# A change to a kernel

A Trainium2 kernel in raw Bass. Each change is traced through the code before it is run; then its result is given, and at the end why.

## The inputs

From the reference program:

~~~python
D_MODEL = 1024
BATCH = 1
SEQ = 128
DEPTH = 2
DEC_BATCH = 1
DEC_SEQ = 512
PAST_LEN = 128
GRID_W = 64
HEAD_DIM = 64
H_NA = 6
H_DN = 4
H_DF = 6
W_NA = H_NA * HEAD_DIM
W_DN = H_DN * HEAD_DIM
W_DF = H_DF * HEAD_DIM
DF_QK = HEAD_DIM // 2
WIN_R = 8
WIN_C = 16
QCB = 16
KCB = 32
CONV_K = 5
CHUNK = 64
Q_BLOCK = 128
D_FF = 2816
N_EXPERTS = 8
TOP_K = 2
MOE_FF = 1408
N_DENSE = (DEPTH + 1) // 2
N_MOE = DEPTH // 2
ALPHA = (2 * DEPTH) ** 0.25
BETA_INIT = (8 * DEPTH) ** -0.25
LN_EPS = 1e-5
RMS_EPS = 1e-6
ROPE_BASE = 10000.0
NEG_INF = -1e30
PROJ_SIZES = (W_NA, W_NA, W_NA, 3 * W_DN, W_DN, 2 * H_DN, 2 * H_DN, W_DF, W_DF, W_DF)
P_IN = 3 * W_NA + 4 * W_DN + 4 * H_DN + 3 * W_DF
kernel_name = 'hybrid_natten_deltanet_diffattn_step'
~~~

The reference program's inputs, by name, type and shape:

~~~text
x_prompt: float32 [1, 128, 1024]
x_sample: float32 [1, 512, 1024]
cache_na_k: float32 [1, 2, 128, 6, 64]
cache_na_v: float32 [1, 2, 128, 6, 64]
cache_df_k: float32 [1, 2, 128, 6, 64]
cache_df_v: float32 [1, 2, 128, 6, 64]
state_dn: float32 [1, 2, 2, 4, 64, 64]
c: float32 [1, 1024]
c_ctx: float32 [1024]
ada_w: float32 [2, 1024, 6144]
ada_b: float32 [2, 6144]
w_in: float32 [2, 1024, 3344]
conv_dn: float32 [2, 5, 768]
a_log_dn: float32 [2, 2, 4]
dt_bias_dn: float32 [2, 2, 4]
onorm_dn: float32 [2, 64]
rpb_na: float32 [2, 6, 15, 31]
lambda_df: float32 [2, 4, 32]
subln_df: float32 [2, 64]
w_out: float32 [2, 1024, 1024]
ln1_g: float32 [2, 1024]
ln1_b: float32 [2, 1024]
ln2_g: float32 [2, 1024]
ln2_b: float32 [2, 1024]
ffn_w_gate: float32 [1, 1024, 2816]
ffn_w_up: float32 [1, 1024, 2816]
ffn_w_down: float32 [1, 2816, 1024]
router_w: float32 [1, 1024, 8]
router_b: float32 [1, 8]
moe_w_gate: float32 [1, 8, 1024, 1408]
moe_w_up: float32 [1, 8, 1024, 1408]
moe_w_down: float32 [1, 8, 1408, 1024]
~~~

## The kernel

This version passes the check below. Parts that the changes do not touch are left out, as marked.

~~~python
import math
from contextlib import ExitStack
import numpy as np
import concourse.bass as bass
from concourse import mybir
ALU = mybir.AluOpType
ACT = mybir.ActivationFunctionType
F32 = mybir.dt.float32
U32 = mybir.dt.uint32
F32R = mybir.dt.float32r
AX = mybir.AxisListType
P = 128
# ... lines 13 to 40 left out
BANK = 512
# ... lines 42 to 50 left out
NORM_CUTS = (0, BANK, 2 * BANK, 2 * TOK)
# ... lines 52 to 87 left out
UNITS_DN = 5
JOBS = TILES * (H_NA + H_DF)
SLOTS = 6
def constants():
# ... lines 92 to 98 left out
    for m in range(NLEV):
        s = 1 << m
        low = (i // (2 * s) == j // (2 * s)) & (i // s % 2 == 1) & (j // s % 2 == 0)
        for d, mask in enumerate((low, low.T)):
# ... lines 103 to 139 left out
def build(nc, x_in, cond_in, ada_bias_in, const_in, par_in, ln_in, ada_in, feat_in, tokm_in, out_in,
          unit_in, down_in, moe_gu_in, moe_down_in, zero_in, ctx_na_k, ctx_na_v, ctx_df_k, ctx_df_v, state_in, table_in,
          y_prompt, y_sample, new_na_k, new_na_v, new_df_k, new_df_v, new_state):
    with ExitStack() as ctx:
# ... lines 144 to 150 left out
        psum = ctx.enter_context(nc.psum_tensor("psum", [P, 8 * BANK], F32))
# ... lines 152 to 164 left out
        def bank(b, lo=0, hi=BANK):
            return psum[:, b * BANK + lo:b * BANK + hi]
# ... lines 167 to 169 left out
        ident, upper, lower, ones, blocks = (keep[:, i * P:(i + 1) * P] for i in range(5))
# ... lines 171 to 201 left out
        def words(p):
            return RING_W if p < UF else DOWN_LOADS[p - UF] * BANK
# ... lines 204 to 210 left out
        first_lev = lev_all[:, 0:2 * P].rearrange("p (d j) -> p d j", d=2)
        half_lev = lev_all[:, 2 * P:LEV_W].rearrange("p (d m j) -> p d m j", d=2, m=NLEV - 1)
        A, AQ, E, AS, XX, XT = (b.rearrange("p (d h j) -> p d h j", d=2, h=4) for b in (bA, bAQ, bE, bS, bX, bXT))
# ... lines 214 to 227 left out
        rot = RL[:, 4 * D - BANK:4 * D]
# ... lines 229 to 263 left out
        def sem(name):
            return ctx.enter_context(nc.semaphore(name))
# ... lines 266 to 368 left out
        v_dn = [sem(f"vec_dn{d}") for d in range(2)]
# ... lines 370 to 389 left out
        g_dn = [sem(f"pool_dn{d}") for d in range(2)]
# ... lines 391 to 431 left out
        tile_end = [max(n for n, j in enumerate(jobs) if j[0] == t) for t in range(TILES)]
# ... lines 433 to 452 left out
        for n, (a, b) in enumerate(dn_units[1:], 1):
# ... lines 454 to 469 left out
        DN_PE_N = 2 + 3 * (NLEV - 1) - 1 + 3
        DN_V = 4 + 2 * (NLEV - 1) + 2
        DN_A = 1 + (NLEV - 2) + 1
        DN_G = 6
# ... lines 474 to 479 left out
        def _(sp):
# ... lines 481 to 484 left out
            for l in range(DEPTH):
# ... lines 486 to 523 left out
                for d in range(2):
                    sp.wait_ge(v_dn[d], DN_V * UNITS_DN * l + DN_V * UNITS_DN)
# ... lines 526 to 548 left out
                if l == 0:
                    for u in range(DENSE_UNITS):
                        for p in range(UNIT_LOADS):
# ... lines 552 to 554 left out
                            else:
                                at = sum(DOWN_LOADS[:p - UF]) * BANK
# ... lines 557 to 591 left out
        def _(pe):
            pe.wait_ge(s_const, 32)
            pe.matmul(bank(7, 0, 8), ident, ident[:, 0:8], start=True, stop=True).then_inc(ring_used, CREDIT)
            for l in range(DEPTH):
# ... lines 596 to 622 left out
                def turn_input(second):
                    for k in range(KD):
# ... lines 625 to 627 left out
                        for t in range(1, TILES):
                            pe.transpose(bank(b, (t - 1) * P, t * P), xt[t][:, k * P:(k + 1) * P], ident)
                        pe.transpose(bank(b + 1, 0, P), xt[0][:, k * P:(k + 1) * P], ident).then_inc(s_tr, 1)
# ... lines 631 to 634 left out
                for i in range(FEAT_TILES):
# ... lines 636 to 644 left out
                    for k in range(KD):
                        if i == 0:
                            pe.wait_ge(v_htl, 16 * l + k + 1)
                        for m, (w, x) in enumerate(((hi, HT_HI), (hi, HT), (lo, HT_HI))):
# ... lines 649 to 656 left out
                for n in range(25):
# ... lines 658 to 669 left out
                    for k in range(KD):
                        for m, (x, w) in enumerate(((HT_HI, hi), (HT_HI, lo), (HT, hi))):
                            wk = w[:, k, :] if c < TOKM_LOADS else w[:, k, :].unsqueeze(1).broadcast_to([P, 8, 16])
# ... lines 673 to 701 left out
                for j, i in enumerate((3, 4, 5, 15, 16, 17)):
                    mm = pe.transpose(bank(6 + j // 4, (j % 4) * P, (j % 4 + 1) * P), FT[:, i, 0:P], ident)
# ... lines 704 to 711 left out
                pe.wait_ge(v_norm, 4 * l + 2)
                pe.wait_ge(a_silu, 6 * l + 6)
                for t in range(TILES):
                    for j in range(4):
                        mm = pe.transpose(bank(t, j * P, (j + 1) * P), FT[:, 8 + j, t * P:(t + 1) * P], ident)
                    mm.then_inc(s_kvt, 1)
                pe.wait_ge(a_kout, l + 1)
                pe.wait_ge(v_kout, l + 1)
                pe.wait_ge(v_norm, 4 * l + 4)
                pe.wait_ge(a_kv, 5 * l + 5)
                pe.wait_ge(v_gc, 2 * l + 2)
                for n, tiles in enumerate(dn_units):
                    vb, ab, gb = (c * (UNITS_DN * l + n) for c in (DN_V, DN_A, DN_G))
                    for d in range(2):
                        t, b = tiles[d], 4 * d
                        cols = slice(t * P, (t + 1) * P)
                        if n:
                            pe.wait_ge(v_dn[d], vb)
                            pe.wait_ge(v_st[d], UNITS_DN * l + n)
                        for r in (0, 1):
                            rows = slice(r * HD, (r + 1) * HD)
                            for q in range(2):
                                pe.matmul(bank(b + r, q * P, (q + 1) * P), FT[rows, 8 + q, cols],
                                          FT[rows, 8 + q, cols], start=True, stop=True)
                            for q in range(2):
                                pe.matmul(bank(b + r, (2 + q) * P, (3 + q) * P), FT[rows, 8 + q, cols],
                                          FT[rows, 6 + q, cols], start=True, stop=True)
                        for h in range(4):
                            col = gct[:, gcol[d][t] + h:gcol[d][t] + h + 1]
                            mm = pe.matmul(bank(b + 2, h * P, (h + 1) * P), col.broadcast_to([P, P]), ident,
                                           start=True, stop=True)
                        mm.then_inc(s_dn[d], 1)
                    if n < UNITS_DN - 1:
                        if n == 0:
# ... lines 746 to 755 stand in the diff
                            pe.wait_ge(v_dn[d], vb + 2 + 2 * m)
                            for h in range(4):
                                if m < NLEV - 1:
                                    for r in (0, 1):
                                        at = slice(r * HD, (r + 1) * HD)
                                        mm = pe.matmul(bank(4 * d, h * P + r * HD, h * P + (r + 1) * HD)[at], A[at, d, h, at], XT[at, d, h, at],
                                                       start=True, stop=True, tile_position=(r * HD, r * HD))
                                else:
                                    mm = pe.matmul(bank(4 * d, h * P, (h + 1) * P), A[:, d, h, :], XT[:, d, h, :],
                                                   start=True, stop=True)
                            mm.then_inc(s_dn[d], 1)
                            if m > 1:
                                if m > 2:
                                    pe.wait_ge(a_dn[d], ab + m - 1)
                                for h in range(4):
                                    mm = pe.transpose(bank(4 * d + 1, h * P, (h + 1) * P), XT[:, d, h, :], ident)
                                mm.then_inc(s_dn[d], 1)
                        for d in range(2):
                            pe.wait_ge(v_dn[d], vb + 3 + 2 * m)
# ... lines 775 to 781 stand in the diff
                                        at = slice(r * HD, (r + 1) * HD)
                                        mm = pe.matmul(bank(4 * d + 2, h * P, h * P + HD)[at], XX[at, d, h, at], WH[at, d, h, :],
                                                       start=True, stop=True, tile_position=(r * HD, r * HD))
                                else:
                                    mm = pe.matmul(bank(4 * d + 2, h * P, (h + 1) * P), XX[:, d, h, :], WH[:, d, h, :].unsqueeze(1).broadcast_to([P, 2, HD]),
                                                   start=True, stop=True)
                            mm.then_inc(s_dn[d], 1)
                        if m == STATE_LEVEL:
                            if n < UNITS_DN - 1:
                                pe.wait_ge(a_ada, 4 * ADA_LOADS * l + 4 * ADA_BLOCKS[n + 1][1])
                            S = states[0 if n == 0 else 1]
                            if n == 0:
                                pe.wait_ge(g_st, l + 1)
                            if n == 1:
                                pe.wait_ge(s_state_in, 16 * (l + 1))
                            for d in range(2):
                                cols = slice(tiles[d] * P, (tiles[d] + 1) * P)
                                for q in range(2):
                                    pe.matmul(bank(4 * d + 3, q * P, (q + 1) * P), FT[:, 8 + q, cols], S[:, d, q, :], start=True, stop=True)
                                for q in range(2):
                                    mm = pe.matmul(bank(4 * d + 3, (2 + q) * P, (3 + q) * P), FT[:, 6 + q, cols], S[:, d, q, :],
                                                   start=True, stop=True)
                                mm.then_inc(s_dn[d], 1)
                    for d in range(2):
                        pe.wait_ge(v_dn[d], vb + DN_V - 2)
                        for h in range(4):
                            mm = pe.matmul(bank(4 * d, h * HD, (h + 1) * HD), XT[:, d, h, :], RB[:, d, h * HD:(h + 1) * HD],
                                           start=True, stop=True)
# ... lines 810 to 816 stand in the diff
                        for q in range(2):
                            mm = pe.matmul(bank(4 * d + 2, q * P, (q + 1) * P), KTL[:, d, q * P:(q + 1) * P],
                                           VN[:, d, q * P:(q + 1) * P], start=True, stop=True)
                        mm.then_inc(s_dn[d], 1)
                for d in range(2):
                    pe.wait_ge(v_dn[d], DN_V * UNITS_DN * (l + 1))
                    pe.wait_ge(v_st[d], UNITS_DN * (l + 1))
                def scores(j):
                    t, kind, h = jobs[j]
                    for i in range(1 if kind == "na" else 2):
                        it = first_item[j] + i
                        b = 2 * (it % 3)
                        if it >= 3:
                            pe.wait_ge(a_exp, n_items * l + it - 2)
                        if kind == "na":
                            rows, qi, ki = slice((h % 2) * HD, (h % 2 + 1) * HD), h // 2, 3 + h // 2
                        else:
                            r = ((h % 2) * 2 + i) * DFQ
                            rows, qi, ki = slice(r, r + DFQ), 12 + h // 2, 15 + h // 2
                        q = FT[rows, qi, t * P:(t + 1) * P]
                        pos = (r, 0) if kind == "df" else ((h % 2) * HD, 0)
                        if t == 0:
                            mm = pe.matmul(bank(b, 0, P), q, FT[rows, ki, 0:P], start=True, stop=True, tile_position=pos)
                        elif kind == "na":
                            pe.wait_ge(s_ctx_na, 32 * (l + 1))
                            pe.wait_ge(g_tab, H_NA * l + h + 1)
                            j0 = 7 - 2 * (t - 1) - 1
                            near_bias = tab[:, h, j0:j0 + ROWS, :].rearrange("p r k -> p (r k)")
                            for g in range(2):
                                pe.matmul(bank(b + g, 0, HALF), q, FT[rows, ki, g * HALF:(g + 1) * HALF],
                                          start=True, stop=False, tile_position=pos)
                            pe.matmul(bank(b, P, HALF), ident, near_bias[:, 0:HALF - P], start=False, stop=True)
                            mm = pe.matmul(bank(b + 1, 0, HALF), ident, near_bias[:, HALF - P:4 * P], start=False, stop=True)
                        else:
                            pe.wait_ge(s_ctx_df, 32 * (l + 1))
# ... lines 852 to 855 left out
                def turn_probs(j):
# ... lines 857 to 864 left out
                    for s in range(1 if t == 0 else TILES):
# ... lines 866 to 868 left out
                        mm = pe.transpose(dst, pr[:, s * P:(s + 1) * P], ident)
# ... lines 870 to 893 left out
                for t in range(TILES):
                    pe.wait_ge(v_fin, TILES * l + t + 1)
                    for g in range(2):
# ... lines 897 to 899 left out
                        for j in range(4):
                            k = 4 * g + j
                            mm = pe.transpose(bank(n % 4, j * P, (j + 1) * P), O[:, t, k * P:(k + 1) * P], ident)
                        mm.then_inc(s_ot, 1)
                def gate_rows(second):
                    for c in range(2):
                        for g in range(2):
                            for j in range(4):
                                k = 4 * g + j
                                m = 2 * (KD * (5 if second else 2) + k) + c
                                mm = pe.matmul(bank(4 + 2 * c + g, j * P, (j + 1) * P), mod[:, m:m + 1].broadcast_to([P, P]),
                                               ident, start=True, stop=True)
# ... lines 912 to 915 left out
                for n in range(20):
# ... lines 917 to 922 left out
                    for k in range(KD):
                        for m, (x, w) in enumerate(((OT_HI, hi), (OT_HI, lo), (OT, hi))):
# ... lines 925 to 936 left out
                for u in range(DENSE_UNITS if l == 0 else 0):
                    U = units_before(l) + u
                    for f in range(UF):
# ... lines 940 to 951 left out
                        for i in range(2):
                            for k in range(KD):
                                for n, (w, x) in enumerate(((hi, HT_HI), (hi, HT), (lo, HT_HI))):
# ... lines 955 to 961 left out
                    for c, n_blocks in enumerate(DOWN_LOADS):
# ... lines 963 to 965 left out
                        hi, lo = (r32(w).rearrange("p (n d) -> p n d", d=BANK)
                                  for w in (hi_at(p, words(p)), slot[p % RING][:, 0:words(p)]))
                        for j in range(n_blocks):
# ... lines 969 to 973 left out
                            for n, t in enumerate((0, 1, 2, 3, 4) if g == 0 else (4, 0, 1, 2, 3)):
# ... lines 975 to 980 left out
                                for m, (x, w) in enumerate(((HID_HI, hi), (HID_HI, lo), (HID_LO, hi))):
# ... lines 982 to 987 left out
                pe.matmul(bank(6, 0, 8), ident, ident[:, 0:8], start=True, stop=True).then_inc(ring_used, 1)
# ... lines 989 to 993 left out
            def turn_back(n):
# ... lines 995 to 997 left out
                for j in range(4):
                    mm = pe.transpose(bank(4 + n % 4, j * P, (j + 1) * P), HT[:, 4 * g + j, t * P:(t + 1) * P], ident)
# ... lines 1000 to 1003 left out
            for t in range(TILES):
                mm = pe.transpose(bank(2, t * EXPERTS, (t + 1) * EXPERTS), lgT[:, t * P:(t + 1) * P], ident[0:EXPERTS, 0:EXPERTS])
# ... lines 1006 to 1011 left out
            for t in range(TILES - 1):
                n = TILES - 1 - t
                pe.matmul(bank(3, (t + 1) * EXPERTS, TILES * EXPERTS), ones,
                          c3[:, t:t + 1, :].broadcast_to([P, n, EXPERTS]), start=False, stop=(t == TILES - 2))
            pe.matmul(bank(2, 64, 64 + TILES * EXPERTS), ones, m_both, start=True, stop=True).then_inc(s_route, 1)
            def turn_rows(i):
# ... lines 1018 to 1020 left out
                for k in range(KD):
                    mm = pe.transpose(bank(6 + k // 4, (k % 4) * P, (k % 4 + 1) * P), XS[i % 2][:, k * P:(k + 1) * P], ident)
                mm.then_inc(s_mxt, 1)
            def turn_hidden(i, f):
# ... lines 1025 to 1028 left out
                pe.transpose(bank(2 + h % 2, 0, P), HG[h % 4], ident).then_inc(s_mtr, 1)
            pe.wait_ge(a_hb, 2 * TILES)
            turn_rows(0)
            for i in range(ITEMS):
                for f in range(UF):
# ... lines 1034 to 1040 left out
                    for k in range(KD):
                        cols = slice(k * P, (k + 1) * P)
                        for m, (x, w) in enumerate(((XT_HI, hi), (XT_HI, lo), (XT_LO, hi))):
# ... lines 1044 to 1052 left out
                for c in range(DN_LOADS):
# ... lines 1054 to 1059 left out
                    for j in range(m_words(p) // D):
                        f = 2 * c + j
                        pe.wait_ge(v_mhl, UF * i + f + 1)
                        for g in range(2):
                            at = slice(j * D + g * BANK, j * D + (g + 1) * BANK)
                            for m, (x, w) in enumerate(((GT_HI, hi), (GT_HI, lo), (GT_LO, hi))):
# ... lines 1066 to 1074 left out
        def _(act):
            act.wait_ge(s_cond, 32)
            link = Links(act, a_link)
            def spread_cond():
                act.activation(scond.rearrange("p (k r c) -> p k r c", k=KD, r=16),
                               cond.rearrange("p (k c) -> p k c", k=KD).unsqueeze(2).broadcast_to([P, KD, 16, 2]),
                               ACT.Silu).then_inc(s_scond, 1)
            spread_cond()
            for l in range(DEPTH):
                def move_input(second, ks):
                    for k in ks:
                        act.wait_ge(s_tr, 16 * l + 8 * second + k + 1)
                        at = 2 * (3 * KD * second + k)
                        for c, (lo, hi, src) in enumerate(((0, P, bank(2 * (k % 4) + 1, 0, P)), (P, TOK, bank(2 * (k % 4))))):
# ... lines 1089 to 1123 left out
                for i in range(1, FEAT_TILES, 2):
# ... lines 1125 to 1130 left out
                    act.activation(FT[:, i, :].rearrange("p (g t) -> p g t", g=2),
                                   psum[:, b * BANK:(b + 2) * BANK].rearrange("p (g t) -> p g t", g=2)[:, :, 0:HALF],
# ... lines 1133 to 1179 left out
                for n in range(UNITS_DN):
                    pb, vb = (c * (UNITS_DN * l + n) for c in (DN_PE_N, DN_V))
                    for d in range(2):
                        act.wait_ge(v_dn[d], vb + 1)
# ... lines 1184 to 1189 left out
                    for m in range(1, NLEV - 1):
                        for d in range(2):
                            act.wait_ge(s_dn[d], pb + dn_pe("turn", m))
                            act.copy(XX[:, d], bank(4 * d + 1).rearrange("p (h j) -> p h j", h=4)).then_inc(a_dn[d], 1)
# ... lines 1194 to 1198 left out
                def exps(j):
                    t, kind, h = jobs[j]
                    for i in range(1 if kind == "na" else 2):
# ... lines 1202 to 1208 left out
                        else:
                            src = psum[:, b * BANK:(b + 2) * BANK].rearrange("p (g t) -> p g t", g=2)[:, :, 0:HALF]
# ... lines 1211 to 1244 left out
                def move_gate_rows(second):
                    for c in range(2):
                        for g in range(2):
                            act.wait_ge(s_gb, 8 * l + 4 * second + 2 * c + g + 1)
                            act.copy(g_row[c][:, g * BANK:(g + 1) * BANK], bank(4 + 2 * c + g)).then_inc(a_gb, 1)
# ... lines 1250 to 1266 left out
                for u in range(DENSE_UNITS if l == 0 else 0):
# ... lines 1268 to 1276 left out
                    for f in range(UF):
# ... lines 1278 to 1280 left out
                        act.activation(HID_LO[:, f, :].rearrange("p (g t) -> p g t", g=2),
                                       psum[:, b * BANK:(b + 2) * BANK].rearrange("p (g t) -> p g t", g=2)[:, :, 0:HALF],
# ... lines 1283 to 1299 left out
            def rows_high(i):
                act.wait_ge(s_mxt, i + 1)
                act.copy(r32(XT_HI), psum[:, 6 * BANK:8 * BANK]).then_inc(a_mxh, 1)
# ... lines 1303 to 1305 left out
            def move_out(i):
                if i >= 2:
                    act.wait_ge(s_mst, 16 * (i - 1))
                for g in range(2):
                    act.wait_ge(s_mdn, 2 * i + g + 1)
                    act.copy(OE[i % 2][:, g * BANK:(g + 1) * BANK], bank(4 + g)).then_inc(a_mo, 1)
            for q in range(M_AHEAD):
                moe_high(q)
            for n in range(2 * TILES):
                act.wait_ge(s_hb, n + 1)
                act.copy(HB[:, n // 2, (n % 2) * BANK:(n % 2 + 1) * BANK], bank(4 + n % 4)).then_inc(a_hb, 1)
# ... lines 1317 to 1352 left out
        def _(v):
            for i, (s, n) in enumerate(((v_x2, 1), (v_acc, ADDED), (v_hid, 1)), 1):
                v.memset(unused[:, i:i + 1], 0.0).then_inc(s, n)
            def biases(l, n):
                v.tensor_copy(ada_bias, ada_bias_all[:, n]).then_inc(v_ab, 1)
                v.wait_ge(v_ab, 2 * l + 1)
                b3 = ada_bias.rearrange("p (s c f) -> p s c f", s=2, c=3)[:, :, 1, :]
                v.tensor_scalar(b3, b3, 1.0, None, ALU.add).then_inc(v_ab, 1)
            def moe_low(q):
# ... lines 1362 to 1365 left out
                v.tensor_tensor(r32(w), w, high(M_HIGH[q % M_HI][:, 0:n]), ALU.subtract).then_inc(v_mlo, 1)
            def route():
# ... lines 1368 to 1371 left out
                v.tensor_copy(lgT.rearrange("p (g t) -> p g t", g=2),
                              psum[0:EXPERTS, 0:2 * BANK].rearrange("p (g t) -> p g t", g=2)[:, :, 0:HALF]).then_inc(v_route, 1)
                v.wait_ge(s_route, TURNED)
                link(v.tensor_tensor(lg.rearrange("p (t e) -> p t e", t=TILES), bank(2, 0, 40).rearrange("p (t e) -> p t e", t=TILES),
                                     par[:, PR_RB:PR_RB + EXPERTS].unsqueeze(1).broadcast_to([P, TILES, EXPERTS]), ALU.add))
# ... lines 1377 to 1385 left out
                for j in range(2):
                    link(v.tensor_tensor(pick[:, j], iota8.unsqueeze(1).broadcast_to([P, TILES, EXPERTS]),
                                         picked[:, j].unsqueeze(2).broadcast_to([P, TILES, EXPERTS]), ALU.is_equal))
                v.tensor_tensor(m_both, m_pick[:, 0:40], m_pick[:, 40:80], ALU.add).then_inc(v_route, 1)
                top3 = top.rearrange("p (t e) -> p t e", t=TILES)
                v.tensor_tensor(wts[:, 0:5].unsqueeze(2), top3[:, :, 1:2], top3[:, :, 0:1], ALU.subtract).then_inc(v_route, 1)
# ... lines 1392 to 1395 left out
                link(v.tensor_tensor(gt, m_n.unsqueeze(2).broadcast_to([P, EXPERTS, 4]), thr.unsqueeze(1).broadcast_to([P, EXPERTS, 4]), ALU.is_gt))
                link(v.tensor_reduce(m_more_n, gt, AX.X, ALU.add))
                tri3 = m_tri.rearrange("p (e j) -> p e j", e=EXPERTS)
                link(v.tensor_tensor(tri3, m_more_n.unsqueeze(1).broadcast_to([P, EXPERTS, EXPERTS]),
# ... lines 1400 to 1402 left out
                link(v.tensor_tensor(m_base, m_base, first, ALU.subtract))
                at3 = m_at.rearrange("p (t e) -> p t e", t=TILES)
                link(v.tensor_scalar(m_at, bank(3, 0, 40), float(P), None, ALU.is_gt))
                link(v.tensor_tensor(at3, at3, m_base.unsqueeze(1).broadcast_to([P, TILES, EXPERTS]), ALU.mult))
                link(v.tensor_tensor(at3, at3, first.unsqueeze(1).broadcast_to([P, TILES, EXPERTS]), ALU.add))
                link(v.tensor_tensor(m_at, m_at, bank(3, 0, 40), ALU.add))
                sel = m_sel.rearrange("p (j c) -> p j c", j=2)
                link(v.tensor_tensor(sel, m_at.unsqueeze(1).broadcast_to([P, 2, 40]), m_pick.rearrange("p (j c) -> p j c", j=2), ALU.mult))
# ... lines 1411 to 1414 left out
                link(v.tensor_tensor(cmp, nums.unsqueeze(2).broadcast_to([P, MORE_ITEMS, EXPERTS]),
                                     m_cum.unsqueeze(1).broadcast_to([P, MORE_ITEMS, EXPERTS]), ALU.is_ge))
# ... lines 1417 to 1422 left out
            def moe_items():
                def rows_low(i):
                    v.wait_ge(a_mxh, i + 1)
                    v.tensor_tensor(r32(XT_LO), psum[:, 6 * BANK:8 * BANK], high(XT_HI), ALU.subtract).then_inc(v_mxl, 1)
                rows_low(0)
                for i in range(ITEMS):
                    for p in range(ITEM_LOADS):
# ... lines 1430 to 1434 left out
                        if 1 <= p < UF:
                            h = UF * i + p - 1
                            v.wait_ge(a_mhh, h + 1)
                            v.tensor_tensor(r32(GT_LO[:, h % UF, :]), bank(2 + h % 2, 0, P), high(GT_HI[:, h % UF, :]),
                                            ALU.subtract).then_inc(v_mhl, 1)
# ... lines 1440 to 1442 left out
                        if p == UF:
                            h = UF * i + p - 1
                            v.wait_ge(a_mhh, h + 1)
                            v.tensor_tensor(r32(GT_LO[:, h % UF, :]), bank(2 + h % 2, 0, P), high(GT_HI[:, h % UF, :]),
                                            ALU.subtract).then_inc(v_mhl, 1)
# ... lines 1448 to 1451 left out
            link(v.tensor_reduce(pick_cond, ident.rearrange("p (g i) -> p i g", g=4)[:, 0:2, :], AX.X, ALU.add))
            v.wait_ge(s_cond, 32)
            biases(0, slice(0, 6 * KD))
            for l in range(DEPTH):
                v.wait_ge(s_par, 16 * (l + 1))
                v.wait_ge(a_ada, 4 * ADA_LOADS * l + 4 * ADA_FIRST)
                def move_input(second, ks):
                    for k in ks:
                        v.wait_ge(s_tr, 16 * l + 8 * second + k + 1)
                        at = 2 * (3 * KD * second + k)
                        for c, (lo, hi, src) in enumerate(((0, P, bank(2 * (k % 4) + 1, 0, P)), (P, TOK, bank(2 * (k % 4))))):
                            v.tensor_scalar(HT[:, k, lo:hi], src, mod[:, at + 2 * KD + c:at + 2 * KD + c + 1],
                                            mod[:, at + c:at + c + 1], ALU.mult, ALU.add).then_inc(v_ht, 1)
                def input_low(k, second):
                    v.wait_ge(a_hth, 16 * l + 8 * second + k + 1)
                    v.tensor_tensor(r32(HT[:, k, :]), HT[:, k, :], high(HT_HI[:, k, :]), ALU.subtract).then_inc(v_htl, 1)
                def projection_low(n):
                    v.wait_ge(a_ph, PROJ * l + n + 1 + (n >= FEAT_LOADS))
                    w = slot[fixed_slot(FIRST_FEAT + n)]
                    v.tensor_tensor(r32(w), w, high(proj_hi[n % 2]), ALU.subtract).then_inc(v_pl, 1)
# ... lines 1472 to 1480 left out
                for i in range(0, FEAT_TILES, 2):
                    if i == FEAT_TILES - 2:
                        v.wait_ge(a_ph, PROJ * l + FEAT_LOADS + 1)
                        v.tensor_tensor(r32(ab_lo), par[:, PR_WAB:PR_WAB + KD * 16], high(ab_hi), ALU.subtract).then_inc(v_pl, 1)
# ... lines 1485 to 1487 left out
                    v.tensor_scalar(FT[:, i, :].rearrange("p (g t) -> p g t", g=2),
                                    psum[:, b * BANK:(b + 2) * BANK].rearrange("p (g t) -> p g t", g=2)[:, :, 0:HALF],
# ... lines 1490 to 1509 left out
                z3, b3 = (x.rearrange("p (t c) -> p t c", t=TILES) for x in (z, beta))
# ... lines 1511 to 1517 left out
                for n in range(0, 25, 2):
# ... lines 1519 to 1524 left out
                    if n == 4:
                        v.wait_ge(a_tokm, 12 * l + 2)
                        v.wait_ge(v_tokm, 13 * l + 3)
                        link(v.tensor_tensor(z3, ab[:, :, 0:8], par[:, PR_DTB:PR_DTB + 8].unsqueeze(1).broadcast_to([P, TILES, 8]), ALU.add))
# ... lines 1529 to 1531 left out
                    if n == 10:
                        v.wait_ge(a_gate, 6 * l + 3)
                        v.wait_ge(v_z, l + 1)
                        link(v.tensor_tensor(zr, zr, sp, ALU.add))
                        v.scalar_tensor_tensor(gg.rearrange("p (t c) -> p t c", t=TILES), zr.rearrange("p (t c) -> p t c", t=TILES), -1.0,
                                               alog[:, 0:8].unsqueeze(1).broadcast_to([P, TILES, 8]), ALU.mult, ALU.mult).then_inc(v_g, 1)
                        link(v.tensor_scalar(beta, beta, 1.0, None, ALU.add))
                        link(v.reciprocal(beta, beta))
                    if n == 16:
                        v.wait_ge(s_gc, l + 1)
                        v.tensor_copy(gct, bank(4, 0, 80)).then_inc(v_gc, 1)
                        v.wait_ge(v_gc, 2 * l + 1)
                        v.tensor_tensor(tl, gct[:, 40:80], gct[:, 0:40], ALU.subtract).then_inc(v_gc, 1)
                    if n == 22:
                        v.wait_ge(a_gate, 6 * (l + 1))
                        for d in range(2):
                            v.tensor_tensor(egb[:, 20 * d:20 * d + 20].rearrange("p (t c) -> p t c", t=TILES),
                                            eg[:, 20 * d:20 * d + 20].rearrange("p (t c) -> p t c", t=TILES),
                                            b3[:, :, 4 * d:4 * d + 4], ALU.mult).then_inc(v_beta, 1)
                    if n % 4 == 0 and n:
                        rotate(n // 4 - 1)
                v.wait_ge(s_kt, 2 * l + 2)
                v.tensor_copy(kout[:, 512:768], bank(7, 0, 256)).then_inc(v_kout, 1)
                for j in (2, 3, 0, 1):
                    x = FT[:, 6 + j, :]
                    v.wait_ge(a_rs, 2 * l + (1 if j >= 2 else 2))
                    v.scalar_tensor_tensor(x, x, HD ** -0.5 if j < 2 else 1.0, norms[j], ALU.mult, ALU.mult).then_inc(v_norm, 1)
                def dirs(ap, d, t):
                    return ap[:, gcol[d][t]:gcol[d][t] + 4]
                v.wait_ge(v_beta, 2 * (l + 1))
                id4 = ident.unsqueeze(1).broadcast_to([P, 4, P])
                for n, tiles in enumerate(dn_units):
                    pb, ab_, gb, vb = (c * (UNITS_DN * l + n) for c in (DN_PE_N, DN_A, DN_G, DN_V))
                    def out4(b, w=P):
                        return bank(b, 0, 4 * w).rearrange("p (h j) -> p h j", h=4)
                    def wide(col, w):
                        return col.unsqueeze(2).broadcast_to([P, 4, w])
# ... lines 1569 to 1587 stand in the diff
                        link(v.tensor_tensor(O1[:, d].rearrange("p (h j) -> p h j", h=4),
                                             bank(4 * d + 3, 256, 512).rearrange("p (h j) -> p h j", h=4),
                                             wide(dirs(eg, d, tiles[d]), HD), ALU.mult))
                    for m in range(1, NLEV):
# ... lines 1592 to 1598 stand in the diff
                        for d in range(2):
                            x = changing4(XT[:, d], d, m)
                            v.wait_ge(s_dn[d], pb + dn_pe("follow", m))
                            ins = v.tensor_tensor(x, x, out4(4 * d + 2)[:, :, 0:HD].rearrange("p h (n c) -> p h n c", c=1 << m), ALU.subtract)
                            ins.then_inc(v_dn[d], 1)
                        if STATE_LEVEL <= m < STATE_LEVEL + 2:
                            right_sides(m - STATE_LEVEL)
                    for d in range(2):
                        t = tiles[d]
                        o = O[:, t, W_NA:W_NA + W_DN]
                        v.wait_ge(s_dn[d], pb + DN_PE_N)
                        v.tensor_tensor(O1[:, d], O1[:, d], bank(4 * d + 1, 0, 256), ALU.add).then_inc(v_dn[d], 1)
                        v.wait_ge(v_dn[d], vb + DN_V - 1)
                        if n:
                            v.wait_ge(v_dn[1 - d], DN_V * (UNITS_DN * l + n))
                        else:
                            v.wait_ge(v_dn[0], vb + DN_V - (0 if d else 1))
                        if first_touch[(t, d)]:
                            v.tensor_copy(o, O1[:, d]).then_inc(v_dn[d], 1)
                        else:
                            v.tensor_tensor(o, o, O1[:, d], ALU.add).then_inc(v_dn[d], 1)
                        if n == 1 or n == 0:
                            v.wait_ge(s_state_in, 16 * (l + 1))
                        for h in range(4):
                            r, q = (h % 2) * HD, h // 2
                            blk = S[r:r + HD, d, q, r:r + HD]
                            c = cd[r:r + HD, gcol[d][t] + h:gcol[d][t] + h + 1]
                            ins = v.scalar_tensor_tensor(blk, blk, c, bank(4 * d + 2, q * P + r, q * P + r + HD)[r:r + HD], ALU.mult, ALU.add)
                            if h < 3:
                                link(ins)
                        ins.then_inc(v_st[d], 1)
                lp = par[:, PR_LAM:PR_LAM + 4 * DFQ].rearrange("p (i f) -> p i f", i=4)
                for i in range(2):
                    link(v.tensor_tensor(lampr[:, 0:DFQ], lp[:, 2 * i], lp[:, 2 * i + 1], ALU.mult))
# ... lines 1633 to 1638 left out
                link(v.tensor_tensor(lam, lamw[:, 1:2], lamw[:, 0:1], ALU.subtract))
                link(v.tensor_tensor(lam, lam, par[:, PR_SC:PR_SC + 1], ALU.subtract))
                link(v.tensor_scalar(subw, par[:, PR_SUB:PR_SUB + HD], par[:, PR_SC + 1:PR_SC + 2], None, ALU.mult))
                def maxima(j):
                    t, kind, h = jobs[j]
                    for i in range(1 if kind == "na" else 2):
# ... lines 1645 to 1649 left out
                        src = psum[:, b * BANK:(b + 2) * BANK].rearrange("p (g t) -> p g t", g=2)[:, :, 0:HALF] if t else bank(b, 0, P)
# ... lines 1651 to 1682 left out
                def square_sums(t):
                    o = O[:, t, W_NA:D]
                    v.wait_ge(v_o, JOBS * l + tile_end[t] + 1)
                    for d in range(2):
                        v.wait_ge(v_dn[d], DN_V * UNITS_DN * (l + 1))
# ... lines 1688 to 1694 left out
                def normalize(t):
# ... lines 1696 to 1699 left out
                    link(v.tensor_tensor(heads(o, nh), heads(o, nh), ss.unsqueeze(2).broadcast_to([P, nh, HD]), ALU.mult))
                    od, oc = O[:, t, W_NA:W_NA + W_DN], O[:, t, W_NA + W_DN:D]
                    link(v.tensor_tensor(heads(od, H_DN), heads(od, H_DN), par[:, PR_ON:PR_ON + HD].unsqueeze(1).broadcast_to([P, H_DN, HD]), ALU.mult))
                    link(v.tensor_tensor(od, od, VT[:, t, 768:1024], ALU.mult))
                    v.tensor_tensor(heads(oc, H_DF), heads(oc, H_DF), subw.unsqueeze(1).broadcast_to([P, H_DF, HD]), ALU.mult).then_inc(v_fin, 1)
# ... lines 1705 to 1723 left out
                def outputs_low(t):
                    for g in range(2):
# ... lines 1726 to 1728 left out
                        v.tensor_tensor(r32(OT[block]), bank(n % 4).rearrange("p (k j) -> p k j", k=4), high(OT_HI[block]),
                                        ALU.subtract).then_inc(v_ot, 1)
# ... lines 1731 to 1733 left out
                def layer_norms(which, done, stats, order):
                    for n, t in enumerate(order):
# ... lines 1736 to 1741 left out
                    for t in order:
                        link(v.scalar_tensor_tensor(xt[t], xt[t], mv[:, 2 * t:2 * t + 1], ln_g, ALU.subtract, ALU.mult))
# ... lines 1744 to 1767 left out
                for u in range(DENSE_UNITS if l == 0 else 0):
                    U = units_before(l) + u
                    def weights_low(p):
                        v.wait_ge(a_hi, UNIT_LOADS * U + p + 1)
                        w = slot[p % RING][:, 0:words(p)]
                        v.tensor_tensor(r32(w), w, high(hi_at(p, words(p))), ALU.subtract).then_inc(v_lo, 1)
                    def hidden_low(f):
                        v.wait_ge(a_hh, UF * U + f + 1)
                        h = HID_LO[:, f, :]
                        v.tensor_tensor(r32(h), h, high(HID_HI[:, f, :]), ALU.subtract).then_inc(v_hl, 1)
                    def add(g):
                        for n, t in enumerate((0, 1, 2, 3, 4) if g == 0 else (4, 0, 1, 2, 3)):
                            b = t if t < 4 else (4, 7)[g]
                            acc = ACC[:, t, g * BANK:(g + 1) * BANK]
                            v.wait_ge(s_down, ADDS * U + TILES * g + n + 1)
                            v.tensor_tensor(acc, bank(b), acc, ALU.add).then_inc(v_acc, 1)
                    for f in range(UF):
# ... lines 1785 to 1789 left out
                        v.tensor_tensor(h, h, psum[:, b * BANK:(b + 2) * BANK].rearrange("p (g t) -> p g t", g=2)[:, :, 0:HALF],
# ... lines 1791 to 1806 left out
                if l == 0:
                    for n, t in enumerate((4, 0, 1, 2, 3)):
# ... lines 1809 to 1813 left out
                else:
# ... lines 1815 to 1825 left out
                    def last_norm(t):
                        v.wait_ge(v_var, NORMS * DEPTH - 1 + t + 1)
                        link(v.scalar_tensor_tensor(xt[t], xt[t], mv[:, 2 * t:2 * t + 1], ln_g, ALU.subtract, ALU.mult))
# ... lines 1829 to 1842 left out
        def _(pool):
# ... lines 1844 to 1860 left out
                        q = m_load(i, p)
                        if q >= M_SLOTS and q % 2:
                            pool.wait_ge(m_used, q - M_SLOTS + 1)
                            pool.dma_start(M_SLOT[q % M_SLOTS][:, 0:m_words(p)], m_source(p, e)).then_inc(s_ml[q % M_SLOTS], 16)
                pool.wait_ge(s_mst, 16 * ITEMS)
                for t in range(TILES):
                    for j in range(2):
                        c = j * TILES + t
                        pool.indirect_dma_start(YS[j][:, t, :], None, ys_dram,
                                                bass.IndirectOffsetOnAxis(ap=m_slotu[:, c:c + 1].bitcast(U32), axis=0)).then_inc(s_gt[t], 16)
                pool.wait_ge(a_gb, 8 * DEPTH)
                for t in range(TILES):
                    pool.wait_ge(v_y, t + 1)
                    y = YS[1][:, t, :]
                    pool.tensor_tensor(y, y, g_row[0 if t == 0 else 1], ALU.mult).then_inc(g_xg, 1)
            for l in range(DEPTH):
                pool.wait_ge(s_const, 32)
                pool.wait_ge(v_x2, mixed_before(l))
                pool.tensor_tensor(st_p, keep[:, 0:4 * P], keep[:, 0:4 * P], ALU.subtract).then_inc(g_st, 1)
                pool.wait_ge(s_rope, 16 * (l + 1))
                for r in range(6):
                    i = 12 + r
                    pool.wait_ge(a_feat if i % 2 else v_feat, 9 * l + i // 2 + 1)
                    if r:
                        pool.wait_ge(v_rot, 12 * l + 2 * r)
                    pool.tensor_tensor(rot, FT[:, i, P:TOK], cosT, ALU.mult).then_inc(g_rot, 1)
                pool.wait_ge(a_kv, 5 * (l + 1))
                pool.wait_ge(s_kv_out, 64 * (l + 1))
                pool.wait_ge(v_beta, 2 * (l + 1))
                pool.wait_ge(a_gate, 6 * (l + 1))
                pool.wait_ge(s_lev, 16 * (l + 1))
                id4 = ident.unsqueeze(1).broadcast_to([P, 4, P])
                b3 = beta.rearrange("p (t c) -> p t c", t=TILES)
                for n, tiles in enumerate(dn_units):
# ... lines 1895 to 1905 stand in the diff
                        pool.tensor_tensor(VB[:, d].rearrange("p (h j) -> p h j", h=4), KV[:, t, 256:512].rearrange("p (h j) -> p h j", h=4),
# ... lines 1907 to 1919 stand in the diff
                for c in range(OUT_LOADS):
                    pool.wait_ge(a_oh, OUT_LOADS * l + c + 1)
                    w = slot[fixed_slot(FIRST_OUT + c)]
                    pool.tensor_tensor(r32(w), w, high(proj_hi[c % 2]), ALU.subtract).then_inc(g_ol, 1)
                if l == 1:
                    moe_pool()
                    break
                pool.wait_ge(v_x1, TILES * (l + 1))
                pool.wait_ge(s_o, 20 * (l + 1))
                zero40 = ones.unsqueeze(1).broadcast_to([P, TILES * KD, P])
                pool.tensor_tensor(acc_r.rearrange("p (n j) -> p n j", j=P), zero40, zero40, ALU.subtract).then_inc(g_acc, 1)
                for u in range(DENSE_UNITS):
                    U = units_before(l) + u
                    pool.wait_ge(a_hi, UNIT_LOADS * U + 1)
                    pool.tensor_tensor(r32(slot[0]), slot[0], high(hi_at(0, RING_W)), ALU.subtract).then_inc(g_lo, 1)
                pool.wait_ge(a_gb, 8 * (l + 1))
                for n, t in enumerate((4, 0, 1, 2, 3)):
                    pool.wait_ge(v_acc, added(DENSE_UNITS) - 4 + n)
                    pool.tensor_tensor(ACC[:, t, :], ACC[:, t, :], g_row[0 if t == 0 else 1], ALU.mult).then_inc(g_xg, 1)
_PROGRAM_INPUTS = ["x", "cond", "ada_bias", "const", "par", "ln", "ada", "feat", "tokm", "out", "unit", "down", "moe_gu", "moe_down", "zero", "ctx_na_k", "ctx_na_v",
                   "ctx_df_k", "ctx_df_v", "state", "table"]
_OUTS = [("y_prompt", (P, D)), ("y_sample", (4 * P, D)), ("new_na_k", (DEPTH, P, W_NA)), ("new_na_v", (DEPTH, P, W_NA)),
         ("new_df_k", (DEPTH, P, W_DF)), ("new_df_v", (DEPTH, P, W_DF)), ("new_dn_state", (DEPTH, 2, H_DN, HD, HD))]
def lay_out(x_prompt, x_sample, cache_na_k, cache_na_v, cache_df_k, cache_df_v, state_dn, c, c_ctx, ada_w, ada_b, w_in,
            conv_dn, a_log_dn, dt_bias_dn, onorm_dn, rpb_na, lambda_df, subln_df, w_out, ln1_g, ln1_b, ln2_g, ln2_b,
            ffn_w_gate, ffn_w_up, ffn_w_down, router_w, router_b, moe_w_gate, moe_w_up, moe_w_down):
    L = DEPTH
    a = {}
    a["x"] = np.concatenate([x_prompt.reshape(P, D), x_sample.reshape(4 * P, D)])
    a["cond"] = np.stack([c_ctx.reshape(KD, P), c.reshape(KD, P)], -1).transpose(1, 0, 2).reshape(P, 2 * KD)
    a["const"] = constants()
    b = ada_b.reshape(L, 6 * KD, P).transpose(2, 0, 1)
    a["ada_bias"] = np.concatenate([b, b[:, -1:]], 1).reshape(P, -1)
    def rows(v):
        return np.broadcast_to(v[:, None, :], (L, P, v.shape[-1]))
# ... lines 1955 to 1965 left out
    rw = np.broadcast_to(router_w.reshape(1, KD, P, EXPERTS).transpose(0, 2, 1, 3).reshape(1, P, KD * EXPERTS), (L, P, KD * EXPERTS))
    a["par"] = np.concatenate([
        rows(subln_df), rows(onorm_dn), rows(a_log_dn.reshape(L, 8)), rows(dt_bias_dn.reshape(L, 8)),
        rows(lambda_df.reshape(L, 4 * DFQ)), np.broadcast_to(router_b[0], (L, P, EXPERTS)),
# ... lines 1970 to 1984 left out
    a["down"] = down.reshape(-1, UF, P, 2, BANK).transpose(0, 2, 3, 1, 4).reshape(-1, P, UF * D)
# ... lines 1986 to 2016 left out
~~~

## The check

Each version is built for the chip and then run in the instruction-level simulator with its race detector on. The run must end, and the outputs must be finite and agree with the reference within bounds. A version can fail by a data race, a semaphore race, a deadlock, NaN or inf, wrong values, a read of memory that it has not written, or a refusal by the build. The simulator fills memory that was never written with NaN and refuses most reads of bytes that still belong to an earlier tile. The race detector takes semaphore waits and drains, with what follows from them, as order. Queue order serves between TensorE's matmuls and transposes, except in the row-tile case below; on another engine it does not order a compute instruction's write after an earlier compute instruction's read, whatever the distance. It also counts as data races, when nothing orders them, two engines on one PSUM bank and 32-partition quadrant, reads included; two matmuls from different row tiles of one tiling mode into one bank and quadrant; and two Pool instructions in which different Q7 cores both read or both write the same 16 partitions, the cores being counted from each operand's start partition. A wait on an engine's compute instruction covers its earlier compute instructions. Most reads of SBUF or PSUM bytes last written under another tensor's name are refused, padding included.

## Change 1, to the kernel above

~~~diff
--- before.py
+++ after.py
@@ -746,10 +746,10 @@
                             pe.wait_ge(s_scond, 2 * l + 2)
                         conditioning(*ADA_BLOCKS[n + 1], (3, 7))
                     for d in range(2):
-                        pe.wait_ge(g_dn[d], gb + 5)
-                        pe.wait_ge(v_dn[d], vb + 3)
+                        pe.wait_ge(g_dn[d], gb + 2)
+                        pe.wait_ge(v_dn[d], vb + 2)
                         for h in range(4):
-                            mm = pe.transpose(bank(4 * d, h * P, (h + 1) * P), AS[:, d, h, :], ident)
+                            mm = pe.transpose(bank(4 * d + 2, h * P, (h + 1) * P), AS[:, d, h, :], ident)
                         mm.then_inc(s_dn[d], 1)
                     for m in range(1, NLEV):
                         for d in range(2):
@@ -775,7 +775,7 @@
                             if m > 1:
                                 pe.wait_ge(a_dn[d], ab + m)
                             else:
-                                pe.wait_ge(g_dn[d], gb + 6)
+                                pe.wait_ge(g_dn[d], gb + 4)
                             for h in range(4):
                                 if m < NLEV - 1:
                                     for r in (0, 1):
@@ -810,7 +810,7 @@
                         mm.then_inc(s_dn[d], 1)
                     for d in range(2):
                         pe.wait_ge(a_dn[d], ab + DN_A)
-                        pe.wait_ge(g_dn[d], gb + 4)
+                        pe.wait_ge(g_dn[d], gb + 6)
                         for h in range(4):
                             pe.matmul(bank(4 * d + 1, h * HD, (h + 1) * HD), AQ[:, d, h, :], VN[:, d, h * HD:(h + 1) * HD],
                                       start=True, stop=True)
@@ -1569,19 +1569,22 @@
                     for d in range(2):
                         v.wait_ge(s_dn[d], pb + 1)
                         v.tensor_tensor(E[:, d], out4(4 * d + 2), wide(dirs(gct, d, tiles[d]), P), ALU.subtract).then_inc(v_dn[d], 1)
+                    def mask_product(d, c, m):
+                        products = psum[:, 4 * d * BANK:(4 * d + 2) * BANK].rearrange("p (r c q j) -> p c q r j", r=2, c=2, q=2)
+                        m4 = m[:, d].rearrange("p (q r) j -> p q r j", r=2)
+                        v.tensor_tensor(m4, products[:, c], m4, ALU.mult).then_inc(v_dn[d], 1)
                     for d in range(2):
-                        v.wait_ge(g_dn[d], gb + 2)
-                        products = psum[:, 4 * d * BANK:(4 * d + 2) * BANK].rearrange("p (r c q j) -> p c q r j", r=2, c=2, q=2)
-                        for c, m in enumerate((A, AQ)):
-                            m4 = m[:, d].rearrange("p (q r) j -> p q r j", r=2)
-                            v.tensor_tensor(m4, products[:, c], m4, ALU.mult).then_inc(v_dn[d], 1)
+                        v.wait_ge(g_dn[d], gb + 1)
+                        mask_product(d, 0, A)
                     for d in range(2):
                         v.wait_ge(s_dn[d], pb + 2)
-                        v.tensor_tensor(XT[:, d], id4, out4(4 * d), ALU.subtract).then_inc(v_dn[d], 1)
+                        v.tensor_tensor(XT[:, d], id4, out4(4 * d + 2), ALU.subtract).then_inc(v_dn[d], 1)
+                        v.wait_ge(g_dn[d], gb + 3)
+                        mask_product(d, 1, AQ)
                     S = states[0 if n == 0 else 1]
                     def right_sides(d):
                         v.wait_ge(s_dn[d], pb + dn_pe("follow", STATE_LEVEL) + 1)
-                        v.wait_ge(g_dn[d], gb + 3)
+                        v.wait_ge(g_dn[d], gb + 5)
                         r4 = RB[:, d].rearrange("p (h j) -> p h j", h=4)
                         link(v.tensor_tensor(r4, out4(4 * d + 3, HD), wide(dirs(egb, d, tiles[d]), HD), ALU.mult))
                         link(v.tensor_tensor(RB[:, d], VB[:, d], RB[:, d], ALU.subtract))
@@ -1592,7 +1595,7 @@
                         for d in range(2):
                             v.wait_ge(s_dn[d], pb + dn_pe("lead", m))
                             if m == 1:
-                                v.wait_ge(g_dn[d], gb + 6)
+                                v.wait_ge(g_dn[d], gb + 2)
                             v.tensor_tensor(WH[:, d].rearrange("p h (n c) -> p h n c", c=1 << m), changing4(out4(4 * d), d, m),
                                             half_lev[:, d, m - 1].rearrange("p (n c) -> p n c", c=1 << m).unsqueeze(1)
                                             .broadcast_to([P, 4, HD >> m, 1 << m]), ALU.mult).then_inc(v_dn[d], 1)
@@ -1895,11 +1898,17 @@
                     pb, ab, vb = (c * (UNITS_DN * l + n) for c in (DN_PE_N, DN_A, DN_V))
                     gb = DN_G * (UNITS_DN * l + n)
                     for d in range(2):
-                        t = tiles[d]
-                        bt = b3[:, t, 4 * d:4 * d + 4]
+                        bt = b3[:, tiles[d], 4 * d:4 * d + 4]
                         pool.wait_ge(a_dn[d], ab + 1)
                         pool.tensor_tensor(A[:, d], E[:, d], bt.unsqueeze(2).broadcast_to([P, 4, P]), ALU.mult).then_inc(g_dn[d], 1)
+                    for d in range(2):
+                        pool.wait_ge(v_dn[d], vb + 2)
+                        pool.tensor_tensor(AS[:, d], A[:, d], first_lev[:, d].unsqueeze(1).broadcast_to([P, 4, P]), ALU.mult).then_inc(g_dn[d], 1)
+                    for d in range(2):
                         pool.tensor_tensor(AQ[:, d], E[:, d], (upper, lower)[d].unsqueeze(1).broadcast_to([P, 4, P]), ALU.mult).then_inc(g_dn[d], 1)
+                    for d in range(2):
+                        pool.wait_ge(g_dn[d], gb + 2)
+                        pool.tensor_tensor(XX[:, d], id4, AS[:, d], ALU.subtract).then_inc(g_dn[d], 1)
                     for d in range(2):
                         t = tiles[d]
                         bt = b3[:, t, 4 * d:4 * d + 4]
@@ -1907,13 +1916,6 @@
                                            bt.unsqueeze(2).broadcast_to([P, 4, HD]), ALU.mult).then_inc(g_dn[d], 1)
                         pool.tensor_tensor(KTL[:, d].rearrange("p (h j) -> p h j", h=4), KV[:, t, 0:256].rearrange("p (h j) -> p h j", h=4),
                                            tl[:, gcol[d][t]:gcol[d][t] + 4].unsqueeze(2).broadcast_to([P, 4, HD]), ALU.mult).then_inc(g_dn[d], 1)
-                    def masked(d):
-                        return pool.tensor_tensor(AS[:, d], A[:, d], first_lev[:, d].unsqueeze(1).broadcast_to([P, 4, P]), ALU.mult)
-                    for d in range(2):
-                        pool.wait_ge(v_dn[d], vb + 2)
-                        masked(d).then_inc(g_dn[d], 1)
-                        pool.wait_ge(g_dn[d], gb + 5)
-                        pool.tensor_tensor(XX[:, d], id4, AS[:, d], ALU.subtract).then_inc(g_dn[d], 1)
                 pool.wait_ge(s_bias_in, 32 * (l + 1))
                 for h in range(H_NA):
                     pool.tensor_tensor(tab[:, h], tab[:, h], win_mask.unsqueeze(1).broadcast_to([P, NA_J, GRID_W]), ALU.add).then_inc(g_tab, 1)
~~~

### Trace

1. Hunks in order.
   - PE first transposes: waits move from `gb + 5`/`vb + 3` to `gb + 2`/`vb + 2`, and the output moves from bank 4d to 4d+2.
   - PE follow at m=1: `gb + 6` becomes `gb + 4`.
   - PE output products: `gb + 4` becomes `gb + 6`.
   - Vector: the A product waits `gb + 1`. XT reads bank 4d+2. The AQ product comes after XT and waits `gb + 3`. `right_sides` waits `gb + 5`.
   - Vector WH write at m=1: `gb + 6` becomes `gb + 2`.
   - Pool: the order becomes A, AS, AQ, XX, VB, KTL, and XX waits `gb + 2`.

2. Pool count per direction and unit. Increments are A 1, AS 2, AQ 3, XX 4, VB 5, KTL 6, matching `DN_G = 6`. Before they were A 1, AQ 2, VB 3, KTL 4, AS 5, XX 6. For unit 0 of layer 0, gb=0. For unit 2, gb=12, so AS is 14 and XX 16. For unit 4 of layer 1, gb=54, so KTL ends at 60. No base shifts.

3. Vector count. E gives vb+1, A vb+2, XT vb+3 and AQ vb+4. Four increments precede the levels, as before, so PE's lead wait `vb + 2 + 2 * m` at m=1 is vb+4. It now covers the AQ product and, before it, XT. The follow wait is vb+5, the WH write. `DN_V` still fits.

4. Does anything hang?
   - Pool issues A0, A1, then waits v_dn[0] and v_dn[1] at vb+2. Vector reaches those after `gb + 1` for each direction, with no other new wait between.
   - AS0 and AS1 free the PE transposes. AQ0 and AQ1 need nothing further.
   - Vector takes s_dn pb+2, writes XT0, then waits g_dn[0] gb+3, which comes from AQ0.
   - PE lead then has vb+4, and follow has gb+4 from XX. XX waits only for its own AS. No cycle closes.

5. Transposes into bank 4d+2. Its earlier content is the broadcast gct, read by `E[:, d]` at vb+1. The PE wait vb+2 covers that read. AS is ready at gb+2. Vector's products view spans banks 4d and 4d+1 only, so the AQ product shares no bank with the transposes in bank 4d+2. For d=1 these are banks 4 and 5 against 6. The conditioning call uses banks 3 and 7. The Trainium skill's PSUM page makes bank and quadrant the unit of conflict, and these differ.

6. Reuse of those banks. Lead m=1 writes bank 4d after vb+4, when both products have been read. Follow m=1 writes bank 4d+2 after vb+5, when XT has read the transposes. Turns start at m=2 and write bank 4d+1, also later. The transposed values sit at columns h*P, which `out4(4 * d + 2)` reads in full. These close.

7. Product values. `mask_product(d, 0, A)` uses `products[:, 0]`, and c=1 pairs with AQ, as in the old enumeration. The view and `m4` are the same expressions. A and AQ are each multiplied in place after Pool wrote them (gb+1, gb+3). One PSUM input and one SBUF input remain legal for Vector.

8. Pool operands. AS reads A after vb+2. AQ reads E, which Vector and ACT finished before ab+1. The next unit's E write follows Vector's own gb+3 wait, so the longer-lived E is covered. XX reads AS after gb+2. All Pool operands are SBUF views over 128 partitions, so each Q7 core keeps its own partitions. VB is read in `right_sides` after gb+5, and KTL by PE after gb+6. The next unit's Pool overwrites come after a new vb+2, which chains past PE's final reads through s_dn and v_dn.

9. The WH write at m=1. The old sequence was:
   - Vector: wait lead, `v.wait_ge(g_dn[d], gb + 6)`, write `WH[:, d]`.
   - Old count 6 is `XX = id4 - AS`. By that point Vector had already observed pb+2, hence old count 5 through PE. The only Pool instruction the wait added was XX.
   - XX reads ident and AS and writes XX. WH reads bank 4d and half_lev, and none of these come from Pool.
   - PE has its own wait for XX at the follow, so the Vector wait did not exist to deliver XX.
   What was it holding? The conflict that fits is a write of WH over bytes XX still reads, meaning AS (bS). ident is constant, and PE multiplies XX by WH, so WH cannot lie on XX.

10. What does the new `gb + 2` cover? It covers AS being written, not XX having read it. Vector had already passed gb+3 for the AQ product, so the new wait adds nothing. XX is gb+4. Every other moved wait was renumbered to the same instruction: XX 6→4 on PE, VB 3→5, KTL 4→6. This one was not.

11. Does another path order XX before WH? Lead m=1 for d waits only vb+4, whose chain reaches AQ (gb+3), and in Pool's issue order XX0 and XX1 come after AQ1. The PE wait on gb+4 stands in the follow, which itself needs vb+5, the WH write. The lead semaphore therefore carries no knowledge of XX. Vector's write of WH[:, 0] and Pool's read of AS[:, 0] are unordered, and likewise for d=1, in every unit and both layers. `XX[:, d]` is a 512-column two-input Pool instruction, so on timing too it may still be reading.

12. The limit of this finding: the definition of WH is in left-out lines, so its overlap with bS is not printed. If WH has storage of its own, the old wait was superfluous and the new one harmless. The old wait's sole effect, protecting XX's read, argues for sharing.

13. Remaining places. ACT's XX copies follow the turns, which come after the PE follow that waited gb+4, so Pool's XX write is ordered before them. ACT's exponent lines are left out; the printed waits vb+1 and ab+1 keep their meaning.

14. Weighing. Counts, banks, values and liveness all hold. The riskiest access is Vector's WH write against Pool's XX read of AS, where the renumbered wait falls two increments short and no other edge replaces it. The forecast is a data race on the AS storage in the first unit, held with moderate confidence because the WH alias is inferred. If WH stands apart, the version passes.

Verdict before the run: it fails with a data race (chance of passing: 39 in 100).

### Result

The version failed with a data race.

~~~text
RaceCondition: Single-core race (core 0)
WRITE(stage) without proper synchronization with prior op READ(stage) which is Pool instruction #19, but this WRITE is only synchronized with Pool instructions through #18.
Prior Instruction I-32135 :  PL TensorTensor wait:S[pool_dn0]>=2 out=[dt.float32@stage_set+22608:[[28420, 128], [1, 512]]] in=[dt.float32@arena_set:[[11460, 128], [0, 4], [1, 128]], dt.float32@stage_set+21584:[[28420, 128], [1, 512]]] op=AluOpType.subtract  update:S[pool_dn0]++1
Current Instruction I-26488 : DVE TensorTensor wait:S[pool_dn0]>=2 out=[dt.float32@stage_set+21584:[[28420, 128], [128, 4], [1, 64]]] in=[dt.float32@psum_set+2:[[4096, 128], [4, 128], [1, 2]], dt.float32@stage_set+16976:[[28420, 128], [0, 4], [1, 64]]] op=AluOpType.mult  update:S[vec_dn0]++1
~~~

## Trying a fix

Steps 9 to 11 found it. Pool #19 is `XX = id4 - AS`, reading `stage_set+21584`; the DVE write of `WH[:, 0]` starts at the same offset, settling step 12's alias. Its wait `pool_dn0>=2` reaches AS only; XX is count 4, in both directions.

~~~diff
--- before.py
+++ after.py
@@ -1596,5 +1596,5 @@
                             v.wait_ge(s_dn[d], pb + dn_pe("lead", m))
                             if m == 1:
-                                v.wait_ge(g_dn[d], gb + 2)
+                                v.wait_ge(g_dn[d], gb + 4)
                             v.tensor_tensor(WH[:, d].rearrange("p h (n c) -> p h n c", c=1 << m), changing4(out4(4 * d), d, m),
                                             half_lev[:, d, m - 1].rearrange("p (n c) -> p n c", c=1 << m).unsqueeze(1)
~~~

Count `gb + 4` is XX's own increment, so WH is written only after Pool's read of AS, for both directions. XX waits only for its direction's AS at `gb + 2` and follows AQ in Pool's order, so no cycle arises and no count shifts. The risk left is a later race through storage laid out in lines not printed, such as one that leaned on the old wait also covering VB and KTL. Chance of passing: 88 in 100.

The patched version passed the check.

The patched version passed, which confirms that waiting for XX's own count clears the race with no new hang; it was not run on a chip. The patch cures the fault. It gives up only an overlap of Vector's WH write at m=1 with Pool's XX of the same direction, which sharing the storage forbids. The rest of the reordering stays, and the printed code shows no other place to mend.

## Why change 1 failed

The deciding rule is the check's: between engines, order comes from semaphore waits and drains, with what follows from them. A wait for the count that says AS is written does not say that a later reader of AS has finished. Before the change, `gb + 6` named XX itself; for d=0, PE's wait on direction 1's count 5 also covered direction 0's XX, which Pool then issued earlier. The reordering took away the second protection, and the wait renumbered to `gb + 2` took away the first.

On a chip the hazard is real: the Trainium skill's overview ("Trainium Architecture — The Big Picture") says engines run independently and unsynchronized access to the same memory is a hazard. A late XX would read WH values; whether timing loses was not run.

The trace in hindsight. The forecast was right. Steps 9 to 11 decided it. The failing run settles step 12's doubt for the first unit's d=0: WH does lie on AS, which the trace inferred with the definitions left out. The patched version's pass agrees.

Step 8, "next unit's Pool overwrites come after a new vb+2", is false for A, which is written after ab+1, itself behind vb+1.

Step 9, "The only Pool instruction the wait added was XX", holds for d=1 only. For d=0, PE's old wait on direction 1's count 5 already covered the earlier XX of direction 0.

Step 10, "Every other moved wait was renumbered to the same instruction", is false: Vector's first product wait went from AQ (2) to A (1), and PE's transpose wait from the AQ product (vb+3) to the A product (vb+2).

To carry over. When an engine's increments are reordered, map each renumbered wait from its old instruction to its new count, and ask whether it guards a read of storage about to be overwritten, not only the arrival of data. The message's equal offsets show that two names can share those bytes.
